# A change to a kernel

A Trainium2 kernel in raw Bass. Each change is traced through the code before it is run; then its result is given, and at the end why.

## The inputs

From the reference program:

~~~python
D_MODEL = 1024
BATCH = 1
SEQ = 256
DEPTH = 2
DEC_BATCH = 1
DEC_SEQ = 64
PAST_LEN = 512
CHUNK = 64
N_A_LAYERS = DEPTH // 2
N_B_LAYERS = DEPTH - N_A_LAYERS
N_DENSE = (DEPTH + 1) // 2
N_MOE = DEPTH // 2
GDN_HEADS = 8
GDN_DK = 128
GDN_DV = 128
GDN_QK_W = GDN_HEADS * GDN_DK
GDN_V_W = GDN_HEADS * GDN_DV
GDN_CONV_DIM = 2 * GDN_QK_W + GDN_V_W
GDN_IN_W = GDN_CONV_DIM + GDN_V_W + 2 * GDN_HEADS
CONV_W = 4
FOX_HEADS = 16
FOX_HEAD_DIM = D_MODEL // FOX_HEADS
FOX_W = FOX_HEADS * FOX_HEAD_DIM
KV_PROJ_W = 2 * FOX_W + FOX_HEADS
Q_BLOCK = 128
D_FF = 2816
N_EXPERTS = 8
TOP_K = 2
D_FF_EXPERT = 2816
NORM_EPS = 1e-6
kernel_name = "yoco_gdn_fox_stream_step"
~~~

The reference program's inputs, by name, type and shape:

~~~text
x_prompt: float32 [1, 256, 1024]
x_sample: float32 [1, 64, 1024]
c_prompt: float32 [1, 1024]
c_sample: float32 [1, 1024]
cache_k: float32 [1, 512, 16, 64]
cache_v: float32 [1, 512, 16, 64]
cache_logf: float32 [1, 512, 16]
state_delta: float32 [1, 1, 8, 128, 128]
state_conv: float32 [1, 1, 3, 3072]
ada_w: float32 [2, 1024, 6144]
ada_b: float32 [2, 6144]
pre_mix_g: float32 [2, 1024]
post_mix_g: float32 [2, 1024]
pre_ffn_g: float32 [2, 1024]
post_ffn_g: float32 [2, 1024]
gdn_w_in: float32 [1, 1024, 4112]
gdn_conv_w: float32 [1, 4, 3072]
gdn_a_log: float32 [1, 8]
gdn_dt_bias: float32 [1, 8]
gdn_o_gain: float32 [1, 128]
gdn_w_out: float32 [1, 1024, 1024]
kv_norm_g: float32 [1024]
kv_ada_w: float32 [1024, 2048]
kv_ada_b: float32 [2048]
kv_w: float32 [1024, 2064]
kv_b_f: float32 [16]
fox_w_q: float32 [1, 1024, 1024]
fox_w_o: float32 [1, 1024, 1024]
ffn_w_gate: float32 [1, 1024, 2816]
ffn_w_up: float32 [1, 1024, 2816]
ffn_w_down: float32 [1, 2816, 1024]
moe_router_w: float32 [1, 1024, 8]
moe_router_b: float32 [1, 8]
moe_w_gate: float32 [1, 8, 1024, 2816]
moe_w_up: float32 [1, 8, 1024, 2816]
moe_w_down: float32 [1, 8, 2816, 1024]
~~~

## The kernel

This version passes the check below. Parts that the changes do not touch are left out, as marked.

~~~python
import numpy as np
import concourse.bass as bass
import concourse.mybir as mybir
from concourse.alu_op_type import AluOpType as ALU
from contextlib import ExitStack
F32 = mybir.dt.float32
F32R = mybir.dt.float32r
I32 = mybir.dt.int32
U32 = mybir.dt.uint32
ACT = mybir.ActivationFunctionType
AX = mybir.AxisListType
P = 128
D = 1024
KT = D // P
TP, TS = 256, 64
T = TP + TS
STREAMS = ((0, TP), (TP, TS))
TOKEN_TILES = ((0, 128), (128, 128), (256, 64))
PAST = 512
H, DK = 8, 128
GC = 2 * H + H // 2
QKV_T = 3 * H
GDN_IN = 4 * D + 2 * H
CONV = 4
FH, FD = 16, 64
FF = 2816
FT = FF // P
NE = 8
EPS = 1e-6
SLAB = 2048
RAW = 6
SPL = 3
# ... lines 33 to 35 left out
LOG_EXP = "natural_log_exp_and_others"
C_AT = 6
N_ADA = 6 * KT
# ... lines 39 to 44 stand in the diff
    def take(self, count):
        before = self.n
        self.n += count
        return before
class Serial:
    def __init__(self, sem):
        self.sem, self.n = sem, 0
    def on(self, eng):
        def run(ins):
            ins.then_inc(self.sem, 1)
            self.n += 1
            eng.wait_ge(self.sem, self.n)
# ... lines 57 to 59 left out
def hbm_outputs(nc):
    out, order = {}, []
# ... lines 62 to 85 left out
        _, name, k0, kts, c0, n = UP[j]
# ... lines 87 to 90 left out
def slab_list(i):
    slabs, first = [], {}
# ... lines 93 to 113 left out
    for e in range(NE):
        for j in range(EXPERT_SLABS):
            slabs.append(moe_parts(i, e, j))
    return slabs, first
def ada_slabs(i):
    def wide(w, c0, c1):
        w = w.rearrange("(k p) n -> p k n", p=P)
# ... lines 121 to 127 stand in the diff
    for n in range(n_slabs):
        if n in before:
            order += [("ada", ADA_GROUP * before[n] + j) for j in range(ADA_GROUP)]
        order.append(("w", n))
    return order
class Kernel:
    def __init__(self, nc, ctx, i, o):
        self.nc, self.ctx, self.i, self.o = nc, ctx, i, o
        self.slabs, self.first = slab_list(i)
# ... lines 137 to 141 left out
        self.place = {item: p for p, item in enumerate(self.ring)}
        sb = self.sb
        self.raw = sb("raw", [P, RAW, SLAB])
        self.x_flat, self.y_flat = sb("xT", [P, 3 * D]), sb("yT", [P, 3 * D])
        self.xT, self.yT = (t[:, 0:KT * T].rearrange("p (k n) -> p k n", k=KT) for t in (self.x_flat, self.y_flat))
# ... lines 147 to 152 left out
        self.mod = sb("mod", [P, 2 * N_ADA + 2 * KT, 2])
        self.vec_b = sb("vec_b", [P, 89])
        self.coef = sb("coef", [P, KT, 2])
# ... lines 156 to 159 left out
        self.ps = [ctx.enter_context(nc.psum_tensor(f"bank{b}", [P, 512], F32)) for b in range(8)]
        self.raw_full = [self.sem(f"raw_full{s}") for s in range(RAW)]
# ... lines 162 to 164 left out
        self.ada_full = [self.sem(f"ada_full{s}") for s in range(2 * SPL)]
        self.ada_read = self.sem("ada_read")
        self.ada_copied, self.ada_turned, self.ada_kept = self.sem("ada_copied"), self.sem("ada_turned"), self.sem("ada_kept")
        self.dve_chain = Serial(self.sem("dve_chain"))
        self.act_chain = Serial(self.sem("act_chain"))
# ... lines 170 to 175 stand in the diff
        self.ada_sum = self.x_flat[:, KT * T + T + 120:KT * T + T + 128]
        self.mask = self.y_flat[:, KT * T:KT * T + 2 * P]
        self.stores = [self.sem("stores")]
# ... lines 179 to 182 left out
    def sb(self, name, shape, dt=F32):
        return self.ctx.enter_context(self.nc.sbuf_tensor(name, shape, dt))
    def sem(self, name):
        return self.ctx.enter_context(self.nc.semaphore(name))
# ... lines 187 to 196 left out
    def slot(self, n):
        return self.at(n) % RAW
# ... lines 199 to 201 left out
    def load_next(self, sp):
# ... lines 203 to 210 left out
        else:
            for words, cols, kts, src in self.slabs[n]:
                width = sum(part[1] for part in self.slabs[n])
                sp.dma_start(self.slab_view(self.raw, p % RAW, words, cols, kts, width), src).then_inc(full, 16)
        self.loaded += 1
    def load_through(self, sp, p):
        while self.loaded <= min(p, len(self.ring) - 1):
            self.load_next(sp)
# ... lines 219 to 228 left out
    def split_hi(self, act, n):
        words = self.used(n)
        act.wait_ge(self.raw_full[self.slot(n)], self.full_count(n))
        if n >= SPL:
            act.wait_ge(self.split_read, n - SPL + 1)
        act.activation(self.halves_of(n)[0][:, 0:words], self.raw[:, self.slot(n), 0:words], ACT.Copy).then_inc(self.hi_ready, 1)
    def split_lo(self, dve, n):
        words = self.used(n)
        dve.wait_ge(self.raw_full[self.slot(n)], self.full_count(n))
        dve.wait_ge(self.hi_ready, n + 1)
        w_hi, w_lo = self.halves_of(n)
        dve.tensor_tensor(w_lo[:, 0:words], self.raw[:, self.slot(n), 0:words], w_hi[:, 0:words], ALU.subtract).then_inc(self.raw_split, 1)
# ... lines 241 to 248 left out
    def ada_load(self, sp, n):
        if n >= 2 * SPL:
            sp.wait_ge(self.ada_read, n - 2 * SPL + 1)
        sp.dma_start(self.ada_ring[n % (2 * SPL)], self.ada_src[n]).then_inc(self.ada_full[n % (2 * SPL)], 16)
    def ada_tile(self, n):
        if ("ada", n) in self.place:
            return self.raw[:, self.place["ada", n] % RAW, :].rearrange("p (k n) -> p k n", n=512)
        return self.ada_ring[n % (2 * SPL)]
    def ada_arrived(self, pe, n):
        if ("ada", n) in self.place:
            p = self.place["ada", n]
            pe.wait_ge(self.raw_full[p % RAW], self.full_at(p))
        else:
            pe.wait_ge(self.ada_full[n % (2 * SPL)], 16 * (n // (2 * SPL) + 1))
    def ada_banks(self, g):
        return (self.ps[0], self.ps[0]) if g < ADA_EARLY else (self.ps[4], self.ps[7])
    def ada_units(self, groups):
        self.ada_first = groups[0]
        self.ada_total = len(groups) * (ADA_GROUP + 1)
        self.ada_done = {"pe": 0, "act": 0, "dve": 0}
    def ada_unit(self, eng, count):
        for _ in range(min(count, self.ada_total - self.ada_done[eng])):
            g, j = divmod(self.ada_done[eng], ADA_GROUP + 1)
# ... lines 272 to 276 left out
    def ada_pe(self, pe, count=1):
        for g, j, n in self.ada_unit("pe", count):
            if j < ADA_GROUP:
                self.ada_arrived(pe, n)
                if j == 0 and g:
                    pe.wait_ge(self.ada_kept, g)
                block, half = divmod(j, 2)
                for q in range(KT // 2):
                    last = pe.matmul(self.ada_banks(g)[0][32 * q:32 * q + 32, :],
                                     self.c_pad[:, half * (KT // 2) + q, C_AT - 2 * block:C_AT - 2 * block + 32],
                                     self.ada_tile(n)[:, q, :], start=(j == 0), stop=(j == ADA_GROUP - 1))
                last.then_inc(self.ada_read, 1)
            else:
                pe.wait_ge(self.ada_copied, g + 1)
                for q in range(4):
                    last = pe.matmul(self.ada_banks(g)[1][:, 8 * q:8 * q + 8], self.ada_rows[:, q * P:(q + 1) * P], self.ada_sum[:],
                                     start=True, stop=True)
                last.then_inc(self.ada_turned, 1)
    def ada_act(self, act, count=1):
        for g, j, n in self.ada_unit("act", count):
            if j == ADA_GROUP:
                act.wait_ge(self.ada_read, n)
                act.activation(self.ada_rows[:], self.ada_banks(g)[0][:], ACT.Copy).then_inc(self.ada_copied, 1)
    def ada_dve(self, dve, count=1):
        for g, j, n in self.ada_unit("dve", count):
            if j == ADA_GROUP:
                dve.wait_ge(self.ada_turned, g + 1)
                tiles = slice(16 * ADA_ORDER[g], 16 * ADA_ORDER[g] + 16)
                mod = self.mod[:, tiles, :].rearrange("p (j q) s -> p q j s", q=4)
# ... lines 306 to 311 stand in the diff
        return pe.matmul(out, w_lo, x_hi, start=False, stop=stop)
    def store(self, eng, q, dst, src):
        eng.dma_start(dst, src).then_inc(self.stores[q], 16)
        self.n_store[q] += 16
    def x_normed(self, kt, s):
        return self.ps[1 + kt // 2][:, kt % 2 * TP:kt % 2 * TP + TP] if s == 0 else self.ps[5][:, kt * TS:(kt + 1) * TS]
    def gain(self, name, layer=0):
        c = self.GAINS[name] + KT * layer
        return self.vec_b[:, c:c + KT]
# ... lines 321 to 323 left out
SH_M, SC_M, GT_M, SH_F, SC_F, GT_F = range(6)
KV_MOD = N_ADA
def setup_phase(k):
    nc, i = k.nc, k.i
    x_tok = k.y_tok
# ... lines 329 to 335 stand in the diff
            nc.semaphore("small_in") as small_in, nc.semaphore("const_ready") as const_ready, \
            nc.semaphore("turned") as turned, nc.semaphore("copied") as copied, \
            nc.semaphore("c_cleared") as cleared, nc.semaphore("c_ready") as cond_ready, nc.Block() as block:
        conds, first, loads, late = [], [], [], []
        k.late = late
        def rows(dst, src):
            loads.append((dst, src))
# ... lines 343 to 353 left out
        for n, name in enumerate(("pre_mix_g", "post_mix_g", "pre_ffn_g", "post_ffn_g")):
            cond(rows_b[16 * n:16 * n + 16], i[name].rearrange("l (r c) -> (l r) c", c=P))
        cond(rows_b[64:72], i["kv_norm_g"].rearrange("(r c) -> r c", c=P))
        cond(rows_b[72:73], i["gdn_o_gain"])
# ... lines 358 to 365 stand in the diff
        other(k.b_router[:], i["moe_router_b"][0].partition_broadcast(P))
        other(k.b_forget[:], i["kv_b_f"].partition_broadcast(P))
        for dst, name in ((k.a_log, "gdn_a_log"), (k.dt_bias, "gdn_dt_bias")):
            for c in range(2):
# ... lines 370 to 389 stand in the diff
            run = k.pool_chain.on(pool)
            pool.memset(k.ones[:], 1.0)
            pool.memset(k.eps[:], EPS)
            pool.memset(k.ident[:], 0.0)
# ... lines 394 to 401 left out
            for n in range(6):
                size = 1 << n
                m = masks[:, n, :].rearrange("p (j r) -> p j r", r=2 * size)
                blocks, first, low = P // (2 * size), (size, 0)[n == 0], (1, -1)[n == 0]
# ... lines 406 to 408 left out
                run(pool.affine_select(out=m, in_=m, compare_op=ALU.is_ge, fill=0.0, base=first + size - 1,
                                       pattern=[[2 * size, blocks], [0, 2 * size]], channel_multiplier=-1))
                last = pool.affine_select(out=m, in_=m, compare_op=ALU.is_ge, fill=0.0, base=(size - 1, -size)[n == 0],
                                          pattern=[[0, blocks], [-low, 2 * size]], channel_multiplier=0)
            last.then_inc(const_ready, 1)
# ... lines 414 to 420 stand in the diff
                    last = pe.transpose(k.ps[6 + n % 2][:, q * width:(q + 1) * width], src, k.ident[0:src.shape[0], 0:src.shape[0]])
                last.then_inc(turned, 1)
            pe.wait_ge(const_ready, 1)
# ... lines 424 to 444 stand in the diff
            for dst, src in conds:
                act.dma_start(dst, src).then_inc(rows_in, 16)
            for dst, src in first:
                act.dma_start(dst, src).then_inc(first_in, 16)
            for dst, src in loads:
                act.dma_start(dst, src).then_inc(small_in, 16)
            act.wait_ge(copied, 1)
# ... lines 452 to 457 left out
            for t, (t0, nt) in enumerate(TOKEN_TILES):
                last = act.activation(row_squares[0:nt, :], x_tok[0:nt, t, :], ACT.Square, accum_out=ss[0:nt, t:t + 1])
                if t < 2:
                    run(last)
# ... lines 462 to 471 stand in the diff
            dve.memset(k.c_pad[:], 0.0).then_inc(cleared, 1)
            dve.wait_ge(const_ready, 1)
            run = k.dve_chain.on(dve)
            for rs in (slice(0, TS), slice(TS, P)):
                last = dve.tensor_copy(k.tri_half[rs, :], k.tri_incl[rs, rs])
            run(last)
# ... lines 478 to 503 stand in the diff
        self.residual, self.rstd = residual, k.rstd
        self.k_coef = k.coef_next if residual else k.coef
        take = {n: s.take for n, s in k.sig.items()}
# ... lines 507 to 515 left out
    def ready(self, pe, kt):
        pe.wait_ge(self.k.sig["lo"].sem, self.lo0 + kt + 1)
    def high_ready(self, pe, kt):
        pe.wait_ge(self.k.sig["hi"].sem, self.hi0 + kt + 1)
    def scaled(self, pe, kt):
        sig = self.k.sig
# ... lines 522 to 527 left out
    def scale_act(self, act, kt):
        k, sig = self.k, self.k.sig
        act.wait_ge(sig["times"].sem, self.timed(kt))
        for s, (c0, n) in enumerate(STREAMS):
            last = act.activation(k.yT[:, kt, c0:c0 + n], k.yT[:, kt, c0:c0 + n], ACT.Identity,
                                  scale=self.k_coef[:, kt, s:s + 1], bias=self.shift[:, kt, s:s + 1])
        last.then_inc(sig["by_act"].sem, 1)
    def scale_dve(self, dve, kt):
        k, sig = self.k, self.k.sig
# ... lines 537 to 549 left out
    def coefs(self, dve):
        k = self.k
        k.dve_chain.on(dve)(dve.tensor_scalar(self.k_coef[:], self.scale, 1.0, None, ALU.add))
        dve.tensor_tensor(self.k_coef[:], self.k_coef[:], self.gain.unsqueeze(2).to_broadcast([P, KT, 2]), ALU.mult).then_inc(k.sig["coef"].sem, 1)
    def early_act(self, act):
        act.wait_ge(self.k.sig["coef"].sem, self.coef0 + 1)
        for kt in range(self.n_act):
# ... lines 557 to 561 left out
        dve.wait_ge(self.k.sig["coef"].sem, self.coef0 + 1)
        for kt in range(self.n_act, KT):
            self.scale_dve(dve, kt)
    def act(self, act):
        k, sig = self.k, self.k.sig
        act.wait_ge(sig["coef"].sem, self.coef0 + 1)
# ... lines 568 to 577 left out
        for kt in range(1, KT):
# ... lines 579 to 583 left out
    def dve(self, dve):
        k, sig = self.k, self.k.sig
        run = k.dve_chain.on(dve)
        def low(kt):
            if self.hi is not None:
                dve.wait_ge(sig["hi"].sem, self.hi0 + kt + 1)
                dve.tensor_tensor(self.lo[:, kt, :], k.yT[:, kt, :], self.hi[:, kt, :], ALU.subtract).then_inc(sig["lo"].sem, 1)
# ... lines 591 to 602 left out
        dve.wait_ge(sig["coef"].sem, self.coef0 + 1)
        for kt in range(self.n_act, KT):
            self.scale_dve(dve, kt)
        for kt in range(4, KT):
# ... lines 607 to 620 left out
        self.k, self.src, self.hi, self.lo = k, src, hi, lo
        self.hi0, self.lo0 = k.sig["hi"].take(KT), k.sig["lo"].take(KT)
# ... lines 623 to 627 left out
        for kt in range(KT):
            act.activation(self.hi[:, kt, :], self.src[:, kt, :], ACT.Copy).then_inc(self.k.sig["hi"].sem, 1)
    def dve(self, dve):
        for kt in range(KT):
            dve.wait_ge(self.k.sig["hi"].sem, self.hi0 + kt + 1)
            dve.tensor_tensor(self.lo[:, kt, :], self.src[:, kt, :], self.hi[:, kt, :], ALU.subtract).then_inc(self.k.sig["lo"].sem, 1)
def mixed_phase(k, n0, n_slabs, n_k, x_hi, x_lo, gate, gain, sums, renewal, row_out=None, modulation=False):
    nc, sig = k.nc, k.sig
# ... lines 636 to 638 left out
    take = {n: sig[n].take for n in sig}
# ... lines 640 to 646 left out
    with nc.Block() as block:
# ... lines 648 to 656 left out
                sp.wait_ge(sig["copied"].sem, copied0 + QKV_T // 4)
# ... lines 658 to 666 left out
        def _(pe):
# ... lines 668 to 681 left out
            def aside(s, step):
# ... lines 683 to 685 left out
            dense_tiles(k, pe, n0, n_slabs, n_k, x_hi, x_lo, k.ps[0:6], bank_free, half_done=sig["part"].sem, aside=aside)
# ... lines 687 to 689 left out
            pe.matmul(sum_bank, k.ones[:], k.squares[:, (KT - 1) % 2, :], start=False, stop=True).then_inc(sig["part"].sem, 1)
# ... lines 691 to 694 left out
            pe.matmul(grown_bank, k.ones[:], grown_sum, start=True, stop=True).then_inc(sig["part"].sem, 1)
            modulate(2)
        @block.scalar
        def _(act):
            def stats(t):
                bank = k.ps[t % 6]
                if t == KT - 2:
                    act.wait_ge(sig["part"].sem, part0 + 1)
# ... lines 703 to 722 left out
            act.wait_ge(sig["coef"].sem, coef0 + 1)
# ... lines 724 to 731 left out
            act.wait_ge(sig["part"].sem, part0 + 2)
# ... lines 733 to 759 left out
            dve.tensor_tensor(k.coef[:], gate, gain.unsqueeze(2).to_broadcast([P, KT, 2]), ALU.mult).then_inc(sig["coef"].sem, 1)
# ... lines 761 to 769 left out
                        dve.tensor_copy(row_out[rows, q // 4, :], k.ps[6 + q // 4][rows, :]).then_inc(sig["copied"].sem, 1)
# ... lines 771 to 778 left out
            dve.wait_ge(sig["part"].sem, part0 + 3)
# ... lines 780 to 810 left out
        for half, q in steps:
# ... lines 812 to 826 left out
def conv_phase(k, h32, h_hi, h_lo, qkv, z_silu, last_rows, lnb, g):
    nc, n0, n_slabs = k.nc, k.first["w_in"], 16
    scale, shift = k.mod_tiles(0, SC_M), k.mod_tiles(0, SH_M)
    hi_done, lo_done = k.sig["hi"].sem, k.sig["lo"].sem
    hi0, lo0 = k.sig["hi"].take(KT), k.sig["lo"].take(KT)
    scaled, scaled0 = k.sig["scaled"].sem, k.sig["scaled"].take(KT)
    with nc.sbuf_tensor("xp", [P, 4, T + 6], F32) as xp, nc.sbuf_tensor("conv_acc", [P, 2, T + 3], F32) as acc, \
            nc.semaphore("z_ready") as z_ready, \
            nc.semaphore("xp_ready") as xp_ready, nc.semaphore("xp_ctx") as xp_ctx, nc.semaphore("conv_done") as conv_done, \
            nc.semaphore("conv_step") as conv_step, nc.semaphore("silu_done") as silu_done, \
            nc.semaphore("rows_kept") as rows_kept, nc.sbuf_tensor("gate_a", [P, 2, GC], F32) as ta, \
            nc.semaphore("ba_done") as ba_done, nc.semaphore("a_ready") as a_ready, nc.semaphore("exp_ready") as exp_ready, \
# ... lines 839 to 843 left out
        def _(sp):
            for n in range(n0 + 3, n0 + n_slabs):
                if n == n0 + RAW + 1:
                    for dst, src in k.late:
                        sp.dma_start(dst, src).then_inc(k.late_in, 16)
                k.load_through(sp, k.at(n))
        @block.tensor
        def _(pe):
            def bank_free(tile):
                if tile - 6 >= QKV_T:
                    pe.wait_ge(z_ready, tile - 5 - QKV_T)
                elif tile >= 6:
                    pe.wait_ge(xp_ready, tile - 5)
            def gate_products(s, step):
                if not GATES_AT <= s < GATES_AT + 2:
                    return
                n = 2 * KT * (s - GATES_AT) + step
                group, kt = divmod(n, KT)
                if n == 0:
                    pe.wait_ge(k.late_in, 16 * len(k.late))
                if group < 2:
                    c = group
                    last = pe.matmul(psum[:, :, H * c:H * c + H], h32[:, kt, P * c:P * c + P], wba[:, kt, :, :], start=(kt == 0),
                                     stop=(kt == KT - 1))
                else:
                    part = group - 2
                    rows, hs = slice(TS * part, TS * part + TS), slice(4 * part, 4 * part + 4)
# ... lines 871 to 878 stand in the diff
        def _(act):
            def silu(t):
                act.wait_ge(conv_done, t + 1)
                act.activation(qkv[:, t, 0:TP], acc[:, t % 2, 0:TP], ACT.Silu)
                act.activation(qkv[:, t, TP:T], acc[:, t % 2, TP + 3:T + 3], ACT.Silu).then_inc(silu_done, 1)
            def finish(s):
                act.wait_ge(k.split_read, n0 + s + 1)
                for t in (2 * s, 2 * s + 1):
                    bank = k.ps[t % 6]
                    if t < QKV_T:
# ... lines 889 to 891 left out
                        act.activation(xp[:, t % 4, 3:3 + TP], bank[:, 0:TP], ACT.Copy)
                        act.activation(xp[:, t % 4, TP + 6:T + 6], bank[:, TP:T], ACT.Copy).then_inc(xp_ready, 1)
                    else:
                        act.activation(z_silu[:, t - QKV_T, :], bank[:, 0:T], ACT.Silu).then_inc(z_ready, 1)
# ... lines 896 to 901 stand in the diff
            for s in range(n_slabs):
                if s >= 1:
                    finish(s - 1)
# ... lines 905 to 909 left out
                if s == GATES_AT + 3:
# ... lines 911 to 916 left out
                    act.activation(ta[:].rearrange("p a j -> p (a j)"), ta[:].rearrange("p a j -> p (a j)"), ACT.Ln, bias=1.0).then_inc(exp_ready, 1)
            finish(n_slabs - 1)
        @block.vector
        def _(dve):
            def conv(t):
# ... lines 922 to 925 left out
                w, x, a = k.conv_cols[:, t, :], xp[:, t % 4, :], acc[:, t % 2, :]
                dve.tensor_scalar(a, x[:, 0:T + 3], w[:, 0:1], None, ALU.mult).then_inc(conv_step, 1)
                for tap in range(1, CONV):
                    dve.wait_ge(conv_step, 3 * t + tap)
# ... lines 930 to 946 stand in the diff
                if s >= 1:
                    for t in (2 * s - 2, 2 * s - 1):
                        if t < QKV_T:
# ... lines 950 to 961 left out
        def _(pool):
            for t in range(QKV_T):
# ... lines 964 to 966 left out
                pool.tensor_copy(xp[:, t % 4, TP + 3:TP + 6], k.conv_cols[:, t, 4:7]).then_inc(xp_ctx, 1)
# ... lines 968 to 970 left out
def unit_phase(k, qkv):
    nc, pieces = k.nc, 2 * H * T // 512
    flat = qkv[:, 0:2 * H, :].rearrange("p t n -> p (t n)")
    sig = k.sig
# ... lines 975 to 978 left out
    with nc.sbuf_tensor("unit_sq", [P, 4, 512], F32) as sq, nc.sbuf_tensor("unit_inv", [P, pieces, 512], F32) as inv, \
# ... lines 980 to 985 left out
        def _(act):
            act.preload_act_table_set(LOG_EXP)
            for j in range(pieces):
                act.wait_ge(summed, summed0 + j + 1)
                act.activation(inv[:, j, :], k.ps[1 + j % 4][:], ACT.Ln, bias=k.eps[:]).then_inc(logs, 1)
            for j in range(pieces):
                act.wait_ge(logs, logs0 + j + 1)
                act.activation(inv[:, j, :], inv[:, j, :], ACT.Exp, scale=-0.5).then_inc(root, 1)
            k.ada_act(act, 5)
        @block.tensor
        def _(pe):
            for j in range(pieces):
# ... lines 998 to 1000 left out
                pe.matmul(k.ps[1 + j % 4][:], k.ones[:], sq[:, j % 4, :], start=True, stop=True).then_inc(summed, 1)
            k.ada_pe(pe, 5)
        @block.vector
        def _(dve):
# ... lines 1005 to 1013 left out
            k.ada_dve(dve, 5)
LEVELS = 5
def delta_phase(k, qkv, lnb, g, oT, z_silu, hi, lo, last_rows):
    nc, i, o = k.nc, k.i, k.o
    HALF = P // 2
    scratch = k.raw[:].rearrange("p a n -> p (a n)")
    def words(a, n):
        return scratch[:, a:a + n]
    with ExitStack() as mem:
        def sb(name, shape):
            return mem.enter_context(nc.sbuf_tensor(name, shape, F32))
        def sem(name):
            return mem.enter_context(nc.semaphore(name))
# ... lines 1027 to 1050 left out
        sig = k.sig
# ... lines 1052 to 1057 left out
        hi_done, hi_done0 = sig["hi"].sem, sig["hi"].take(5)
        lo_done, lo_done0 = sig["lo"].sem, sig["lo"].take(5)
        n_out = k.first["w_out"]
        block = mem.enter_context(nc.Block())
        b = k.ps
        U = (0, 1, 2)
        S = 2
# ... lines 1065 to 1090 left out
        def by64(bank, nh=H):
# ... lines 1092 to 1121 left out
        def _(pe):
            def rows(u):
                pe.wait_ge(ug_ready, u + 1)
                if u:
                    pe.wait_ge(v_ready, u)
                if u < S:
                    for half in range(2):
                        last = pe.matmul(b[1 + half][:], k.ones[:], ug[:, 512 * half:512 * half + 512], start=True, stop=True)
                else:
                    for part, rs in enumerate(both):
                        pe.matmul(b[2][rs, 0:256], k.ones[rs, 0:HALF], ug[rs, 256 * part:256 * part + 256], start=True, stop=False)
                    pe.matmul(b[2][:, 0:256], k.ident[:], k.neg_mask[:].unsqueeze(1).to_broadcast([P, 4, HALF]), start=False, stop=True)
                    last = pe.matmul(b[1][:], k.ones[:], ug[:, 0:512], start=True, stop=True)
                last.then_inc(rows_done, 1)
# ... lines 1136 to 1155 left out
            def turn(u, src, banks):
                for h in range(H):
                    if u < S:
                        last = pe.transpose(by128(banks[h // 4])[:, h % 4, :], src[:, h, :], k.ident[:])
                    else:
                        rs, j = part_of(h)
                        last = pe.matmul(by128(banks[0])[rs, j, :], src[:, h, :], k.ident[:], start=True, stop=True)
                return last
# ... lines 1164 to 1180 left out
            def product(j):
# ... lines 1182 to 1189 left out
                bank = by64(p_bank(j))
# ... lines 1191 to 1210 left out
            def off(c):
                pe.wait_ge(xy_ready, item(LEVELS, c) + 1)
                bank = by64((b[7], b[2])[c])
# ... lines 1214 to 1216 left out
            def join(c):
                pe.wait_ge(join_ready, c + 1)
                pe.wait_ge(w_ready, len(steps))
                bank = by64((b[1], b[7])[c])
# ... lines 1221 to 1311 left out
            for half in range(2):
                for h in range(4 * half, 4 * half + 4):
                    bank = by128((b[1], b[7])[half])
# ... lines 1315 to 1326 left out
        def _(dve):
# ... lines 1328 to 1451 left out
            def low(n):
                dve.wait_ge(hi_done, hi_done0 + n + 1)
                dve.tensor_tensor(piece(lo, n), piece(oT, n), piece(hi, n), ALU.subtract).then_inc(lo_done, 1)
# ... lines 1455 to 1602 left out
def copy_phase(k, n0, n_slabs, n_k, x_hi, x_lo, dst, scale=1.0, renewal=None, rows=None, caches=None, modulation=False):
# ... lines 1604 to 1707 left out
            def low(f):
                dve.wait_ge(hi_ready, f + 1)
                dve.tensor_tensor(a_lo[:, f, :], a32[f % 2], a_hi[:, f, :], ALU.subtract).then_inc(lo_ready, 1)
# ... lines 1711 to 1730 left out
        turned, turned0 = k.sig["turned"].sem, k.sig["turned"].take(8)
        copied, copied0 = k.sig["copied"].sem, k.sig["copied"].take(8)
# ... lines 1733 to 1749 left out
            def rows(out, tiles, j):
                n = tiles[j][1]
                for q in range(j + 1):
                    src, nk = tiles[q]
                    rhs = k.tri_incl[0:nk, 0:n] if q == j else k.ones[0:nk, 0:n]
                    last = pe.matmul(out, src, rhs, start=(q == 0), stop=(q == j))
                return last
# ... lines 1757 to 1766 left out
            def turn(n):
                if n == 0:
                    pe.wait_ge(caches_in, 32)
                elif n == 1:
                    pe.wait_ge(pre, 1)
                elif n == 4:
                    pe.wait_ge(sums_kept, 1)
                if n % 4 >= 2:
                    pe.wait_ge(copied, copied0 + n - 1)
                t, half = divmod(n, 2)
                for q in range(4):
                    last = pe.transpose(turn_bank(n)[:, q * P:(q + 1) * P], past_k[:, t, (4 * half + q) * P:(4 * half + q + 1) * P],
                                        k.ident[:])
                last.then_inc(turned, 1)
# ... lines 1781 to 1865 left out
        self.first, self.rest = first, rest
# ... lines 1867 to 1872 left out
        for part, rs in enumerate((slice(0, FD), slice(FD, P))):
# ... lines 1874 to 1883 left out
        self.turned, self.copied = k.sig["turned"].sem, k.sig["copied"].sem
        self.turned0, self.copied0 = k.sig["turned"].take(6), k.sig["copied"].take(6)
    def pe(self, pe, n):
        t, half = divmod(n, 2)
        t0, nt = TOKEN_TILES[t]
# ... lines 1889 to 1894 left out
        t, half = divmod(n, 2)
        nt = TOKEN_TILES[t][1]
# ... lines 1897 to 1930 left out
        turned, turned_copied, mixed = sem("p_turned"), sem("p_copied"), sem("mixed")
# ... lines 1932 to 1934 left out
        block = mem.enter_context(nc.Block())
        b = k.ps
        own, past = (b[1], b[2]), b[3]
        rows = (slice(0, FD), slice(FD, P))
# ... lines 1939 to 1976 left out
            def turn(p):
                pe.wait_ge(normed, p + 1)
                s = sc[:, p % 3, :]
                for part in range(2):
                    for j in range(3):
                        pe.transpose(b[4 + part][:, j * P:(j + 1) * P], s[:, (3 * part + j) * P:(3 * part + j + 1) * P], k.ident[:])
                for j in range(PAST // P):
                    pe.transpose(b[6][:, j * P:(j + 1) * P], s[:, C_PAST + j * P:C_PAST + (j + 1) * P], k.ident[:])
                pe.transpose(b[5][0:TS, 3 * P:4 * P], s[:, C_NEW:C_PAST], k.ident[:]).then_inc(turned, 1)
# ... lines 1986 to 2030 left out
                def take(out, scores, bias, so_far, lowest):
                    return dve.tensor_tensor_reduce(out, scores, bias, -1.0, so_far, ALU.add, ALU.min, lowest)
# ... lines 2033 to 2050 left out
            def low(p):
                dve.wait_ge(high_copied, p + 1)
                dve.tensor_tensor(o_lo[:, p, :], out_bank(p)[:, 0:T], o_hi[:, p, :], ALU.subtract).then_inc(out_copied, 1)
# ... lines 2054 to 2119 left out
        run, mask = self.k.pool_chain.on(pool), self.mask
        run(pool.memset(self.v_new[TS:P, 2, :], 0.0))
        run(pool.memset(mask[:], 0.0))
        run(pool.affine_select(out=mask[:, P:2 * P], in_=mask[:, P:2 * P], compare_op=ALU.is_ge, fill=MASKED, base=0,
                               pattern=[[-1, P]], channel_multiplier=1))
# ... lines 2125 to 2129 left out
def moe_phase(k, mem, renewal, h32, h_tok, row, w, idx_f, idx, rounds, slots, scattered_in, y_in, final, gates_ready):
# ... lines 2131 to 2143 left out
    with ExitStack() as sems:
        def sem(name):
            return sems.enter_context(nc.semaphore(name))
        silu_done, a_done, turned, a_hi_done, a_lo_done = (sem(n) for n in ("e_silu_done", "e_act_done", "e_turned", "e_hi", "e_lo"))
# ... lines 2148 to 2153 left out
        picked, one, two, place = (sb(n, [P, 3, NE]) for n in ("picked", "one", "two", "place"))
# ... lines 2155 to 2160 left out
        side_turned, side_turned0 = k.sig["part"].sem, k.sig["part"].take(1)
# ... lines 2162 to 2166 left out
        block = sems.enter_context(nc.Block())
# ... lines 2168 to 2278 left out
        def _(pe):
# ... lines 2280 to 2297 left out
            def turn_rows(src, n):
                t, half = divmod(n, 2)
                t0, nt = TOKEN_TILES[t]
# ... lines 2301 to 2344 left out
            def turn(r, e, c):
                pe.wait_ge(a_done, silus(r, e, c) + 1)
                if e or c >= 2:
                    pe.wait_ge(a_lo_done, silus(r, e, c) - 1)
                for q in range(CHUNKS[c][1] // P):
                    last = pe.transpose(TB[c % 2][:, q * P:(q + 1) * P], a32[:, c % 2, q * P:(q + 1) * P], k.ident[:])
                last.then_inc(turned, 1)
            def run_round(r):
# ... lines 2353 to 2360 left out
                for e in range(NE):
# ... lines 2362 to 2364 left out
                    for j in range(UP_SLABS):
                        c, name, k0, kts, _, n = UP[j]
                        bank = G[name == "moe_w_up"]
# ... lines 2368 to 2398 left out
                for t, (t0, nt) in enumerate(TOKEN_TILES):
                    for n in range(2):
                        c = slice(512 * n, 512 * n + 512)
                        bank = (G, TB, Y)[t][n][0:nt, :]
# ... lines 2403 to 2410 left out
        def _(act):
# ... lines 2412 to 2466 left out
            def scale(r, t, by):
# ... lines 2468 to 2504 left out
        def _(dve):
# ... lines 2506 to 2592 left out
            def low(r, e, c):
                n = CHUNKS[c][1]
                q = slice(4 * c, 4 * c + n // P)
                dve.wait_ge(a_hi_done, silus(r, e, c) + 1)
                dve.tensor_tensor(a_lo[:, q, :], TB[c % 2][:, 0:n].rearrange("p (q n) -> p q n", n=P), a_hi[:, q, :],
                                  ALU.subtract).then_inc(a_lo_done, 1)
# ... lines 2599 to 2658 left out
        self.rows = k.raw[:, 2:4, :].rearrange("p a n -> p (a n)")[:, 0:3 * D].rearrange("p (t n) -> p t n", t=3)
    def act(self, act):
        k, sums, root = self.k, self.sums, self.k.sig["root"].sem
        run = k.act_chain.on(act)
# ... lines 2663 to 2670 left out
        nt = TOKEN_TILES[2][1]
# ... lines 2672 to 2679 left out
        k, sums, rows = self.k, self.sums, self.rows
# ... lines 2681 to 2701 left out
        nt = TOKEN_TILES[2][1]
# ... lines 2703 to 2710 left out
        for t, (t0, nt) in enumerate(TOKEN_TILES):
# ... lines 2712 to 2714 left out
def build(nc, i, o):
    ctx = ExitStack()
    with ctx:
# ... lines 2718 to 2720 left out
        k.c_pad = ctx.enter_context(nc.sbuf_tensor("c_pad", [P, KT, 32 + C_AT], F32))
        k.ada_rows = k.squares[:].rearrange("p a n -> p (a n)")[:, 0:512]
# ... lines 2723 to 2726 left out
        k.masks = early.enter_context(nc.sbuf_tensor("masks", [P, 6, TS], F32))
        k.tri_half = early.enter_context(nc.sbuf_tensor("tri_half", [P, TS], F32))
        k.neg_mask = early.enter_context(nc.sbuf_tensor("neg_mask", [P, TS], F32))
        k.conv_cols = early.enter_context(nc.sbuf_tensor("conv_cols", [P, QKV_T, 7], F32))
        split = ctx.enter_context(ExitStack())
# ... lines 2732 to 2738 stand in the diff
            return tuple(stack.enter_context(nc.sbuf_tensor(f"{name}_{part}", [P, tiles, T], F32R)) for part in ("hi", "lo"))
        with ExitStack() as gdn:
            def sb(name, shape, dt=F32):
                return gdn.enter_context(nc.sbuf_tensor(name, shape, dt))
            with nc.sbuf_tensor("z_silu", [P, H, T], F32) as z_silu:
# ... lines 2744 to 2746 left out
            with nc.sbuf_tensor("qkv", [P, QKV_T, T], F32) as qkv:
# ... lines 2748 to 2751 left out
            with nc.sbuf_tensor("lnb", [P, GC], F32) as lnb, nc.sbuf_tensor("g", [P, GC], F32) as g:
                with ExitStack() as s:
                    h32 = k.yT
                    h_hi, h_lo = parts(s, "h_mix0")
# ... lines 2756 to 2769 left out
            mixed_phase(k, k.first["w_out"], 4, [KT], o_hi, o_lo, k.mod_tiles(0, GT_M), k.gain("post_mix", 0),
                        sb("mix_sums", [P, 6, T]), to_ffn, row_out, modulation=True)
        early.close()
        with ExitStack() as s:
            a_hi, a_lo = parts(s, "ffn_act", FT)
            with ExitStack() as s2:
                h_hi, h_lo = parts(s2, "h_ffn0")
# ... lines 2777 to 2779 left out
            mixed_phase(k, k.first["ffn_down"], 12, [8, 8, 6], a_hi, a_lo, k.mod_tiles(0, GT_F), k.gain("post_ffn", 0),
                        s.enter_context(nc.sbuf_tensor("ffn_sums", [P, 6, T], F32)), to_kv, modulation=True)
        slots = nc.dram_tensor("slot_rows_far", (NE * SLOTS, D), F32).ap()
        with ExitStack() as s:
            def sb(name, shape, dt=F32):
                return s.enter_context(nc.sbuf_tensor(name, shape, dt))
            h_hi, h_lo = parts(s, "h_one")
# ... lines 2787 to 2798 left out
                        Renewal(k, k.gain("pre_mix", 1), k.mod_tiles(1, SC_M), k.mod_tiles(1, SH_M), False, False))
# ... lines 2800 to 2826 left out
def kernel(**inputs):
# ... lines 2828 to 2832 left out
    got = run_bass_kernel_spmd(nc, [{f"in_{name}": a for name, a in arrays.items()}], core_ids=[0]).results[0]
    order = [("y", 0), ("y", 1)] + [(name, s) for s in range(2) for name in ("k", "v", "logf", "delta", "conv")]
    return tuple(got[f"out_{name}{s}"] for name, s in order)
~~~

## The check

Each version is built for the chip and then run in the instruction-level simulator with its race detector on. The run must end, and the outputs must be finite and agree with the reference within bounds. A version can fail by a data race, a semaphore race, a deadlock, NaN or inf, wrong values, a read of memory that it has not written, or a refusal by the build. The simulator fills memory that was never written with NaN and refuses most reads of bytes that still belong to an earlier tile.

## Change 1, to the kernel above

~~~diff
--- before.py
+++ after.py
@@ -39,6 +39,7 @@
 ADA_GROUP = 8
 ADA_ORDER = (0, 1, 2, 5, 6, 3, 4)
 ADA_EARLY = 5
+FIRST_BLOCKS = (0, 2, 1, 3)
 class Signal:
     def __init__(self, sem):
         self.sem, self.n = sem, 0
@@ -121,7 +122,7 @@
         return [w[:, k0:k0 + KT // 2, c:c + 512] for c in range(c0, c1, 512) for k0 in (0, KT // 2)]
     ada = i["ada_w"]
     every = wide(ada[0], 0, 6 * D) + wide(i["kv_ada_w"], 0, 2 * D) + wide(ada[1], 0, 6 * D)
-    return [every[ADA_GROUP * g + j] for g in ADA_ORDER for j in range(ADA_GROUP)]
+    return [every[ADA_GROUP * g + (2 * FIRST_BLOCKS[j // 2] + j % 2 if g == 0 else j)] for g in ADA_ORDER for j in range(ADA_GROUP)]
 def ring_order(first, n_slabs):
     before = {first["ffn_up"] + AHEAD: ADA_EARLY, first["kv_w"] + AHEAD: ADA_EARLY + 1}
     order = []
@@ -170,6 +171,8 @@
         self.pool_chain = Serial(self.sem("pool_chain"))
         self.sig = {n: Signal(self.sem(f"mix_{n}")) for n in ("scaled", "added", "squared", "summed", "part", "logs", "root", "coef",
                                                               "times", "by_act", "by_dve", "hi", "lo", "crossed", "grown", "old", "turned", "copied")}
+        self.half_copied, self.half_turned = self.sig["copied"].sem, self.sig["turned"].sem
+        self.sig["copied"].take(1), self.sig["turned"].take(1)
         self.rstd = self.x_flat[:, KT * T:KT * T + T]
         self.coef_next = sb("coef_next", [P, KT, 2])
         self.vec_a = self.x_flat[:, KT * T + T + 8:KT * T + T + 120]
@@ -306,6 +309,31 @@
                 bias = self.vec_a[:, tiles].rearrange("p (j q) -> p q j", q=4).unsqueeze(3).to_broadcast([P, 4, 4, 2])
                 got = self.ada_banks(g)[1][:, 0:32].rearrange("p (q j s) -> p q j s", q=4, j=4)
                 dve.tensor_tensor(mod, got, bias, ALU.add).then_inc(self.ada_kept, 1)
+    def first_pe(self, pe, n):
+        part, j = divmod(n, ADA_GROUP // 2)
+        block, half = FIRST_BLOCKS[n // 2], n % 2
+        bank = (self.ps[0], self.ps[7])[part]
+        self.ada_arrived(pe, n)
+        for q in range(KT // 2):
+            last = pe.matmul(bank[32 * q:32 * q + 32, :], self.c_pad[:, half * (KT // 2) + q, C_AT - 2 * block:C_AT - 2 * block + 32],
+                             self.ada_tile(n)[:, q, :], start=(j == 0), stop=(j == ADA_GROUP // 2 - 1))
+        last.then_inc(self.ada_read, 1)
+    def first_turn(self, pe, part):
+        pe.wait_ge((self.half_copied, self.ada_copied)[part], 1)
+        bank = (self.ps[0], self.ps[6])[part]
+        for q in range(4):
+            last = pe.matmul(bank[:, 8 * q:8 * q + 8], self.ada_rows[:, q * P:(q + 1) * P], self.ada_sum[:], start=True, stop=True)
+        last.then_inc((self.half_turned, self.ada_turned)[part], 1)
+    def first_act(self, act, part):
+        act.wait_ge(self.ada_read, (part + 1) * ADA_GROUP // 2)
+        act.activation(self.ada_rows[:], (self.ps[0], self.ps[7])[part][:], ACT.Copy).then_inc((self.half_copied, self.ada_copied)[part], 1)
+    def first_dve(self, dve, part):
+        dve.wait_ge((self.half_turned, self.ada_turned)[part], 1)
+        bank, blocks = (self.ps[0], self.ps[6])[part], slice(part, 4, 2)
+        mod = self.mod[:, 0:16, :].rearrange("p (j q) s -> p q j s", q=4)[:, :, blocks, :]
+        bias = self.vec_a[:, 0:16].rearrange("p (j q) -> p q j", q=4)[:, :, blocks].unsqueeze(3).to_broadcast([P, 4, 2, 2])
+        got = bank[:, 0:32].rearrange("p (q j s) -> p q j s", q=4, j=4)[:, :, blocks, :]
+        return dve.tensor_tensor(mod, got, bias, ALU.add)
     def three(self, pe, out, w_hi, w_lo, x_hi, x_lo, start, stop):
         pe.matmul(out, w_hi, x_hi, start=start, stop=False)
         pe.matmul(out, w_hi, x_lo, start=False, stop=False)
@@ -329,7 +357,7 @@
     with nc.sbuf_tensor("row_squares", [P, D], F32) as row_squares, \
             nc.sbuf_tensor("rows_a", [112, P], F32) as rows_a, \
             nc.sbuf_tensor("rows_b", [89, P], F32) as rows_b, \
-            nc.sbuf_tensor("conv_rows", [7, QKV_T * P], F32) as conv_rows, \
+            nc.sbuf_tensor("conv_rows", [4 * QKV_T, 2, P], F32) as conv_rows, \
             nc.sbuf_tensor("block_masks", [P, 6, P], F32) as masks, \
             nc.sbuf_tensor("x_squares", [P, 3], F32) as ss, nc.sbuf_tensor("x_diag", [P, 3, P], F32) as diag, \
             nc.semaphore("rows_in") as rows_in, nc.semaphore("first_in") as first_in, nc.semaphore("x_root") as root, nc.semaphore("x_diag_ready") as diag_ready, \
@@ -358,8 +386,8 @@
         rows(rows_a[0:48], i["ada_b"][0].rearrange("(r c) -> r c", c=P))
         rows(rows_a[48:64], i["kv_ada_b"].rearrange("(r c) -> r c", c=P))
         rows(rows_a[64:112], i["ada_b"][1].rearrange("(r c) -> r c", c=P))
-        rows(conv_rows[0:4], i["gdn_conv_w"][0])
-        rows(conv_rows[4:7], i["state_conv"][0, 0])
+        rows(conv_rows[:, 0, :], i["gdn_conv_w"][0].rearrange("t (q c) -> (t q) c", c=P))
+        rows(conv_rows[0:3 * QKV_T, 1, :], i["state_conv"][0, 0].rearrange("t (q c) -> (t q) c", c=P))
         other(k.wba[:], i["gdn_w_in"][0].rearrange("(k p) n -> p k n", p=P)[:, :, 4 * D:GDN_IN])
         other(k.wlf[:], i["kv_w"].rearrange("(k p) n -> p k n", p=P)[:, :, 2 * D:2 * D + FH])
         other(k.w_router[:], i["moe_router_w"][0].rearrange("(k p) n -> p k n", p=P))
@@ -370,20 +398,22 @@
                 other(dst[:, H * c:H * c + H], i[name][0].partition_broadcast(P))
             for part in range(2):
                 other(dst[TS * part:TS * part + TS, 2 * H:GC], i[name][0, 4 * part:4 * part + 4].partition_broadcast(TS))
-        turns = [([rows_b[:]], 89, k.vec_b[:].unsqueeze(1))]
+        turns = [([rows_b[:]], 89, k.vec_b[:].unsqueeze(1), 89)]
         for t, (t0, nt) in enumerate(TOKEN_TILES):
             for half in range(2):
                 ins = [x_tok[0:nt, t, (4 * half + q) * P:(4 * half + q + 1) * P] for q in range(4)]
-                turns.append((ins, nt, k.xT[:, 4 * half:4 * half + 4, t0:t0 + nt]))
-        turns.append(([rows_a[:]], 112, k.vec_a[:].unsqueeze(1)))
-        turns.append(([conv_rows[:, q * P:(q + 1) * P] for q in range(QKV_T)], 7, k.conv_cols[:]))
+                turns.append((ins, nt, k.xT[:, 4 * half:4 * half + 4, t0:t0 + nt], nt))
+        turns.append(([rows_a[:]], 112, k.vec_a[:].unsqueeze(1), 112))
+        turns.append(([conv_rows[:, 0, :]], 4 * QKV_T, k.conv_cols[:, :, 0:4].rearrange("p q t -> p t q"), QKV_T))
+        turns.append(([conv_rows[0:3 * QKV_T, 1, :]], 3 * QKV_T, k.conv_cols[:, :, 4:7].rearrange("p q t -> p t q"), QKV_T))
         n_first = 7
         @block.sync
         def _(sp):
-            for n in range(ADA_GROUP - 1):
+            for n in range(ADA_GROUP // 2):
                 k.ada_load(sp, n)
             k.load_through(sp, 0)
-            k.ada_load(sp, ADA_GROUP - 1)
+            for n in range(ADA_GROUP // 2, ADA_GROUP):
+                k.ada_load(sp, n)
             k.load_through(sp, 2)
         @block.gpsimd
         def _(pool):
@@ -414,7 +444,7 @@
         @block.tensor
         def _(pe):
             def turn(n):
-                ins, width, _ = turns[n]
+                ins, width, _, _ = turns[n]
                 if n >= 2:
                     pe.wait_ge(copied, n - 1)
                 for q, src in enumerate(ins):
@@ -424,21 +454,22 @@
             pe.wait_ge(rows_in, 16 * len(conds))
             turn(0)
             pe.wait_ge(cond_ready, 1)
-            k.ada_pe(pe, 2)
+            for n in range(2):
+                k.first_pe(pe, n)
             pe.wait_ge(first_in, 16 * len(first))
             for n in range(1, n_first):
                 turn(n)
-            k.ada_pe(pe, 2)
+            for n in range(2, 4):
+                k.first_pe(pe, n)
+            pe.wait_ge(small_in, 16 * len(loads))
+            for n in range(n_first, len(turns)):
+                turn(n)
             pe.wait_ge(diag_ready, 1)
+            k.first_turn(pe, 0)
             for t, (t0, nt) in enumerate(TOKEN_TILES):
                 for kt in range(KT):
                     out = k.x_normed(kt, t // 2)[:, t0 % TP:t0 % TP + nt]
                     pe.matmul(out, x_tok[0:nt, t, kt * P:(kt + 1) * P], diag[0:nt, t, 0:nt], start=True, stop=True)
-            pe.wait_ge(small_in, 16 * len(loads))
-            for n in range(n_first, len(turns)):
-                turn(n)
-            k.ada_pe(pe, 4)
-            k.ada_pe(pe, 1)
         @block.scalar
         def _(act):
             run = k.act_chain.on(act)
@@ -462,10 +493,8 @@
             run(last)
             run(act.activation(ss[:], ss[:], ACT.Ln, scale=1.0 / D, bias=k.eps[:]))
             act.activation(ss[:], ss[:], ACT.Exp, scale=-0.5).then_inc(root, 1)
+            k.first_act(act, 0)
             k.ahead_hi(act, 0)
-            k.ada_act(act, 4)
-            k.ada_act(act, 4)
-            k.ada_act(act, 1)
         @block.vector
         def _(dve):
             dve.memset(ss[:], 1.0)
@@ -478,26 +507,24 @@
             dve.tensor_scalar(k.neg_mask[:], k.tri_half[:], 1.0, -MASKED, ALU.subtract, ALU.mult)
             dve.tensor_reduce(k.ada_sum[:], k.ident[:].rearrange("p (j c) -> p c j", c=32)[:, 0:8, :], AX.X, ALU.add)
             def copy(n):
-                ins, width, dst = turns[n]
+                ins, width, dst, inner = turns[n]
                 dve.wait_ge(turned, n + 1)
-                src = k.ps[6 + n % 2][:, 0:len(ins) * width].rearrange("p (q n) -> p q n", n=width)
+                src = k.ps[6 + n % 2][:, 0:len(ins) * width].rearrange("p (q n) -> p q n", n=inner)
                 dve.tensor_copy(dst, src).then_inc(copied, 1)
             for n in range(n_first):
                 copy(n)
-            k.ada_dve(dve, 4)
             dve.wait_ge(root, 1)
             for t in range(3):
                 last = dve.tensor_scalar(diag[:, t, :], k.ident[:], ss[:, t:t + 1], None, ALU.mult)
             last.then_inc(diag_ready, 1)
             for n in range(n_first, len(turns)):
                 copy(n)
+            dve.wait_ge(copied, len(turns))
+            run(k.first_dve(dve, 0))
             dve.wait_ge(const_ready, 2)
             for rs in (slice(0, TS), slice(TS, P)):
                 dve.tensor_tensor(k.masks[rs, :, :], masks[rs, :, rs], k.ident[rs, rs].unsqueeze(1).to_broadcast([TS, 6, TS]), ALU.add)
-            dve.wait_ge(copied, len(turns))
             k.ahead_lo(dve, 0)
-            k.ada_dve(dve, 4)
-            k.ada_dve(dve, 1)
 class Renewal:
     def __init__(self, k, gain, scale, shift, halves=True, residual=True):
         self.k, self.gain, self.scale, self.shift, self.hi, self.lo = k, gain, scale, shift, None, None
@@ -871,8 +898,14 @@
                     last = pe.matmul(psum[rows, :, 2 * H:GC], h32[:, kt, TP:T], wba[:, kt, :, hs], start=(kt == 0), stop=(kt == KT - 1))
                 if n == 4 * KT - 1:
                     last.then_inc(ba_done, 1)
+            def beside(s, step):
+                if s == 0 and KT <= step < KT + ADA_GROUP // 2:
+                    k.first_pe(pe, ADA_GROUP // 2 + step - KT)
+                    if step == KT + ADA_GROUP // 2 - 1:
+                        k.first_turn(pe, 1)
+                gate_products(s, step)
             dense_tiles(k, pe, n0, n_slabs, [KT], h_hi, h_lo, k.ps[0:6], bank_free,
-                        (lambda kt: pe.wait_ge(hi_done, hi0 + kt + 1) if kt else pe.wait_ge(lo_done, lo0 + 1), lambda kt: pe.wait_ge(lo_done, lo0 + kt + 1)), aside=gate_products)
+                        (lambda kt: pe.wait_ge(hi_done, hi0 + kt + 1) if kt else pe.wait_ge(lo_done, lo0 + 1), lambda kt: pe.wait_ge(lo_done, lo0 + kt + 1)), aside=beside)
         def read_before(s):
             return (n0) + s
         @block.scalar
@@ -896,6 +929,8 @@
             for kt in range(KT):
                 act.wait_ge(scaled, scaled0 + kt + 1)
                 act.activation(h_hi[:, kt, :], h32[:, kt, :], ACT.Copy).then_inc(hi_done, 1)
+                if kt == KT // 2 - 1:
+                    k.first_act(act, 1)
                 if kt == KT - 2:
                     k.ahead_hi(act, n0 + 1)
             k.ahead_hi(act, n0 + AHEAD - 1)
@@ -930,17 +965,28 @@
                     ins = dve.scalar_tensor_tensor(a, x[:, tap:tap + T + 3], w[:, tap:tap + 1], a, ALU.mult, ALU.add)
                     ins.then_inc(conv_step if tap < CONV - 1 else conv_done, 1)
             run = k.dve_chain.on(dve)
-            run(dve.tensor_scalar(k.coef[:], scale, 1.0, None, ALU.add))
-            run(dve.tensor_tensor(k.coef[:], k.coef[:], k.gain("pre_mix").unsqueeze(2).to_broadcast([P, KT, 2]), ALU.mult))
+            def coefs(part):
+                tiles = slice(4 * part, 4 * part + 4)
+                run(dve.tensor_scalar(k.coef[:, tiles, :], scale[:, tiles, :], 1.0, None, ALU.add))
+                run(dve.tensor_tensor(k.coef[:, tiles, :], k.coef[:, tiles, :],
+                                      k.gain("pre_mix")[:, tiles].unsqueeze(2).to_broadcast([P, KT // 2, 2]), ALU.mult))
+            def low(kt):
+                dve.wait_ge(hi_done, hi0 + kt + 1)
+                dve.tensor_tensor(h_lo[:, kt, :], h32[:, kt, :], h_hi[:, kt, :], ALU.subtract).then_inc(lo_done, 1)
+            coefs(0)
             for kt in range(KT + 1):
+                if kt == KT // 2:
+                    low(kt - 1)
+                    k.first_dve(dve, 1).then_inc(k.ada_kept, 1)
+                    dve.wait_ge(k.ada_kept, 1)
+                    coefs(1)
                 if kt < KT:
                     for s, (c0, n) in enumerate(STREAMS):
                         last = dve.tensor_scalar(h32[:, kt, c0:c0 + n], k.x_normed(kt, s), k.coef[:, kt, s:s + 1],
                                                  shift[:, kt, s:s + 1], ALU.mult, ALU.add)
                     last.then_inc(scaled, 1)
-                if kt:
-                    dve.wait_ge(hi_done, hi0 + kt)
-                    dve.tensor_tensor(h_lo[:, kt - 1, :], h32[:, kt - 1, :], h_hi[:, kt - 1, :], ALU.subtract).then_inc(lo_done, 1)
+                if kt and kt != KT // 2:
+                    low(kt - 1)
             k.ahead_lo(dve, n0 + AHEAD - 1)
             for s in range(n_slabs):
                 k.ahead_lo(dve, n0 + s + AHEAD)
@@ -2732,7 +2778,6 @@
         k.split_buffers(split, "in")
         right = ctx.enter_context(ExitStack())
         k.ada_buffers(right, "start")
-        k.ada_units([0])
         setup_phase(k)
         right.close()
         def parts(stack, name, tiles=KT):
~~~

### Trace

1. The diff in order.
 - `FIRST_BLOCKS`; `ada_slabs` permutes group 0's eight source tiles.
 - `half_copied` and `half_turned` reuse the `mix_copied` and `mix_turned` semaphores, one count each.
 - `first_pe`, `first_turn`, `first_act`, `first_dve`: two half groups on banks 0, 7 and 6, `ada_rows`, `mod`.
 - `conv_rows` becomes [96, 2, 128] with two loads; `turns` gain an inner width.
 - Setup queues: sync load order, tensor order, scalar and vector calls.
 - conv_phase: `beside`, `first_act(act, 1)`, `coefs(part)`, `low`, `first_dve(dve, 1)`.
 - build: `k.ada_units([0])` removed.

2. Permutation. For j = 0..7, `2 * FIRST_BLOCKS[j // 2] + j % 2` gives 0,1,4,5,2,3,6,7. Source n = 2 is therefore block 2, K half 0, and `first_pe` uses block `FIRST_BLOCKS[1]` = 2, half 0. For n = 5, source 3 is block 1, half 1, which also agrees. Part 0 covers blocks 0 and 2, that is shift tiles 0..3 and scale tiles 8..11. Part 1 covers blocks 1 and 3. `slice(part, 4, 2)` selects the same pairs.

3. Half products. `c_pad` columns `6 - 2*block` onward put the two streams in rows 2·block and 2·block+1 of each quadrant. j = 0 starts and j = 3 stops; the other rows get zeros. `first_turn` writes all 32 columns of its bank. In part 0 it overwrites bank 0 only after `half_copied` reaches 1, which is ACT's finished read of bank 0. `first_dve` then waits for `half_turned`. This ordering closes.

4. Convolution rows. Row t·24+q of the 96 rows is transposed to column t·24+q. `n=inner` with 24 reads [p, 4, 24], matching `conv_cols[:, :, 0:4]` viewed as p t q. The state is 72 = 3·24. Identity slices 96 and 72 match the source partitions. There are ten turns, n = 0..9; turn n waits for `copied` >= n-1, so banks 6 and 7 alternate safely.

5. Setup waits. PE does turn 0, tiles 0 and 1, turns 1..6, tiles 2 and 3, turns 7..9, then waits for `diag_ready`. DVE copies 0..6, waits for `root`, makes diag and copies 7..9. ACT gives `root` without needing any late turn, then `first_act(0)` waits for `ada_read` 4. No cycle appears. `first_dve(0)` reads `vec_a` after `copied` reaches 10. The sync loads of n = 6 and 7 wait for `ada_read` 1 and 2, which tiles 0 and 1 supply.

6. Could slab 0 of conv_phase deadlock? DVE waits for `ada_turned` 1 before `coefs(1)`, so PE must reach `first_turn(1)` without needing kt >= 4. The step order in dense_tiles is left out, apart from `for half, q in steps`. Dense tile 1 goes to bank 1, where `x_normed` holds kt 0 and 1. The first wait, `lo_done, lo0 + 1` for kt = 0, means scale 0 and scale 1 are both done, since `low(0)` follows scale 1. That wait suits an order that interleaves the halves, with step numbered half·8+q. Steps 8..11 would then be half 1, q 0..3, needing only kt <= 3. `low(3)` is moved ahead of `first_dve(1)`, which supplies `lo_done` 4. The unseen lines decide this; the printed ones do not show a cycle.

7. Counts in part 1. Tiles 4..7 raise `ada_read` to 8; `first_act(1)` waits for (1+1)·8//2 = 8. `ada_copied`, `ada_turned` and `ada_kept` each end at 1, which is what group 1 expects. Removing `ada_units([0])` removes no wait, since setup no longer calls the unit functions.

8. New coefficients. `coefs(0)` touches tiles 0..3 after setup's `first_dve(0)`. `coefs(1)` follows `wait_ge(k.ada_kept, 1)`. Shift reads for kt >= 4 follow it too. Closed.

9. Who owns the bytes that tiles 4..7 read? They are not shown in the raw ring; the setup loads use `sp.dma_start(self.ada_ring[n % (2 * SPL)], ...)`, so tiles 4,5,6,7 sit in slots 4,5,0,1. The ring comes from `k.ada_buffers(right, "start")`, and build runs `setup_phase(k)` and then `right.close()`. Before the change, all eight tiles were multiplied in setup, which also waited for every DMA of the group. Now `ada_arrived` for n = 4..7 runs only in conv_phase, after the close. No wait for these four loads remains in setup's printed lines.

10. Does something reuse those bytes in time to matter? A tile of [128, 4, 512] float32 is 8 KiB per partition, so six slots are 48 KiB if all are separate. After the close come `z_silu` (10,240 bytes), `qkv` (30,720), `lnb` and `g`, `h_hi` and `h_lo` (10,240 each), `xp` and `acc`. If placed in order from the ring's base, `h_hi` begins near byte 41,120, inside slot 5 (40,960 to 49,152). ACT writes `h_hi` for kt 0..3 and pool fills `xp` before or beside the reads of tiles 4..7. Nothing orders these `h_hi` writes for kt 0..3 after `ada_full` or after PE's read of that slot: for them ACT waits only for `scaled`. The body of `ada_buffers` and some allocation lines are left out, so the exact overlap is not proved.

11. Could these bytes stay free? The raw ring (48 KiB), the two 12 KiB flats, the split halves (about 48 KiB) and small tables come to about 128 KiB before the conv tensors add roughly 68 KiB. Against the 208 KiB usable that the Trainium skill states in its SBUF page, a 48 KiB region left untouched is unlikely. The Trainium skill's DMA page also says only the full completion count means that data has landed, so a late load could write over the new tensors as well.

12. Weighing. The arithmetic, banks 0, 6 and 7, and the counts close. The deadlock question closes only by inference. The strongest fault is the use of ring slots after `right.close()`: loads and matmul reads of those bytes are not ordered against the writes of the tensors that follow. The forecast is a data race in SBUF, with a pass left open if the hidden placement keeps those slots untouched.

Verdict before the run: it fails with a data race (chance of passing: 36 in 100).

### Result

The version failed with a data race.

~~~text
RaceCondition: Single-core race (core 0)
WRITE(xp) without proper synchronization with prior op WRITE(ada_start) that updates ada_full4 to 16, but this WRITE only waited on ada_full4 >= 0. The prior op is SDMA packets on HWDGE queue of SP (qSPDynamicHW) engines 0,1,2,3,4,5,6,7,8,9,10,11,12,13,14,15 (#5 on engine 0).
Prior Instruction I-57 :  SP DMACopy out=[dt.float32@ada_start_set+8192:[[12288, 128], [512, 4], [1, 512]]] in=[dt.float32@in_ada_w_set+512:[[6144, 128], [786432, 4], [1, 512]]] queue=qSPDynamicHW mode=Copy oob_is_err=True cce_op=AluOpType.bypass single_packet=False ant_dge_precooked=True  update:S[ada_full4]+=16
Current Instruction I-1834 :  PL Memset out=[dt.float32@xp_set:[[1304, 128], [1, 3]]] mode=Const constant=0 
~~~

## Trying a fix

Step 9 found it. The prior I-57 is the load of n = 4: `ada_start_set+8192` is slot 4, raising `ada_full4` to 16. The current I-1834 is pool's memset of `xp`, placed on those bytes after `right.close()`, which waited only for `ada_full4` >= 0.

~~~diff
--- before.py
+++ after.py
@@ -253,6 +253,8 @@
         if n >= 2 * SPL:
             sp.wait_ge(self.ada_read, n - 2 * SPL + 1)
-        sp.dma_start(self.ada_ring[n % (2 * SPL)], self.ada_src[n]).then_inc(self.ada_full[n % (2 * SPL)], 16)
+        sp.dma_start(self.ada_tile(n), self.ada_src[n]).then_inc(self.ada_full[n % (2 * SPL)], 16)
     def ada_tile(self, n):
+        if ADA_GROUP // 2 <= n < ADA_GROUP:
+            return self.raw[:, RAW - ADA_GROUP + n, :].rearrange("p (k n) -> p k n", n=512)
         if ("ada", n) in self.place:
             return self.raw[:, self.place["ada", n] % RAW, :].rearrange("p (k n) -> p k n", n=512)
@@ -415,5 +417,5 @@
             for n in range(ADA_GROUP // 2, ADA_GROUP):
                 k.ada_load(sp, n)
-            k.load_through(sp, 2)
+            k.load_through(sp, 1)
         @block.gpsimd
         def _(pool):
@@ -870,4 +872,5 @@
         @block.sync
         def _(sp):
+            sp.wait_ge(k.ada_read, ADA_GROUP)
             for n in range(n0 + 3, n0 + n_slabs):
                 if n == n0 + RAW + 1:
~~~

Tiles 4 to 7 now lie in `raw` slots 2 to 5, which outlive setup, and no space is added. Slabs 0 and 1 keep slots 0 and 1; slabs 2 to 5 load only after `ada_read` reaches 8. `ada_full` counts stay as they were. The risk is a cycle if left-out lines need slab 2 before tile 7 is read, or the hidden step order of `dense_tiles`. A pass is likelier than not. Chance of passing: 77 in 100.

The patched version passed the check.

The run confirms that tiles 4 to 7 in `raw` are clean in the simulator, and that no cycle or second fault followed; the patched version was not run on a chip. It cures the fault: the bytes outlive the reads. It orders a little more than needed, since slot 2 is free at `ada_read` 5 but waits for 8, and slab 2 is no longer loaded in setup. The three hunks were tested only together.

## Why change 1 failed

A later tensor may be written on a buffer's bytes only once the loads into the buffer have landed and the reads of it are done. In the passing kernel, setup's `k.ada_pe` waited for all eight loads through `ada_arrived` and multiplied their tiles before `right.close()`. The rule comes from the message and the code, and from the Trainium skill's DMA page. A chip is exposed too (not run): the load could overwrite `xp`, or PE could multiply `xp` bytes as tile 4.

The trace in hindsight. The forecast was right. Step 9 decided it. Step 10 named `xp`, but its trial layout, "`h_hi` begins near byte 41,120", does not fit the message. Adding its own two 10,240-byte halves puts `xp` at 61,600, past the ring's 49,152, whereas the message has `xp` meeting slot 4, bytes 32,768 to 40,959. Step 10 flagged that placement as hidden, and step 11's "unlikely" was an estimate; the message settles that overlap exists. Step 6's deadlock question rested on left-out dense_tiles lines; the patched version keeps `beside` and finishes, so it closes for the simulator. The counts of steps 2, 4 and 7 hold on recounting.

To carry over. When a change moves the reads of DMA-loaded tiles into a later phase, check whether their buffer is closed in between and which wait still orders the load before the next tensor placed there.
